# Reordering TensorE work for the mLSTM score products and the GLA state and output products, with the job table and PSUM banks adjusted

A Trainium2 kernel in raw Bass, reviewed for correctness before it was run.

## The reference

~~~python
import jax, jax.numpy as jnp
from jax import lax
import numpy as np
D_MODEL = 1024
BATCH = 1
SEQ = 256
DEPTH = 2
GRID_W = 64
N_MEM = 256
HEAD_DIM = 64
N_MIX_HEADS = D_MODEL // HEAD_DIM
ML_HEADS = (3 * N_MIX_HEADS) // 8
NA_HEADS = (N_MIX_HEADS - ML_HEADS) // 2
GLA_HEADS = N_MIX_HEADS - ML_HEADS - NA_HEADS
ML_DIM = ML_HEADS * HEAD_DIM
NA_DIM = NA_HEADS * HEAD_DIM
GLA_DK = HEAD_DIM // 2
GLA_KDIM = GLA_HEADS * GLA_DK
GLA_VDIM = GLA_HEADS * HEAD_DIM
D_MIX = ML_DIM + NA_DIM + GLA_VDIM
GLA_RANK = 16
GLA_TAU = 16.0
NA_KH_MAX = 8
NA_KW = 16
ML_CHUNK = 128
GLA_CHUNK = 64
X_HEADS = 4
X_HEAD_DIM = D_MODEL // X_HEADS
D_FF = ((8 * D_MODEL // 3 + 127) // 128) * 128
EPS = 1e-6
IN_SIZES = (ML_DIM, ML_DIM, ML_DIM, ML_DIM, 4 * ML_HEADS,
            NA_DIM, NA_DIM, NA_DIM,
            GLA_KDIM, GLA_KDIM, GLA_VDIM, GLA_VDIM, 2 * GLA_RANK)
IN_COLS = sum(IN_SIZES)
kernel_name = 'hybrid_mlstm_natten_gla_encoder'
def rms_norm(x, g):
    xf = x.astype(jnp.float32)
    y = xf * lax.rsqrt(jnp.mean(xf * xf, axis=-1, keepdims=True) + EPS)
    return (y * g.astype(jnp.float32)).astype(x.dtype)
def head_rms_norm(h, g, n_heads):
    B, T, C = h.shape
    hh = h.reshape(B, T, n_heads, C // n_heads)
    hh = hh * lax.rsqrt(jnp.mean(hh * hh, axis=-1, keepdims=True) + EPS)
    return hh.reshape(B, T, C) * g.astype(jnp.float32)
def dwconv_centred(x, w, b):
    xp = jnp.pad(x, ((0, 0), (1, 1), (0, 0)))
    return xp[:, :-2] * w[0] + xp[:, 1:-1] * w[1] + xp[:, 2:] * w[2] + b
def to_chunks(a, L):
    B, H, T = a.shape[:3]
    return jnp.moveaxis(a.reshape((B, H, T // L, L) + a.shape[3:]), 2, 0)
def from_chunks(a):
    a = jnp.moveaxis(a, 0, 2)
    return a.reshape(a.shape[:2] + (-1,) + a.shape[4:])
def mlstm_chunkwise(q, k, v, i_pre, f_pre):
    B, H, T, d = q.shape
    L = ML_CHUNK
    logf = jax.nn.log_sigmoid(f_pre)
    xs = tuple(to_chunks(a, L) for a in (q, k, v, i_pre, logf))
    causal = jnp.tril(jnp.ones((L, L), dtype=bool))
    def step(carry, inp):
        C, n, m = carry
        qb, kb, vb, ib, fb = inp
        b = jnp.cumsum(fb, axis=-1)
        g = b[..., -1]
        D = b[..., :, None] - b[..., None, :] + ib[..., None, :]
        D = jnp.where(causal, D, -jnp.inf)
        inter = b + m[..., None]
        m_row = jnp.maximum(inter, jnp.max(D, axis=-1))
        w_inter = jnp.exp(inter - m_row)
        s = jnp.einsum('bhid,bhjd->bhij', qb, kb) * jnp.exp(D - m_row[..., None])
        num = jnp.einsum('bhij,bhje->bhie', s, vb) + w_inter[..., None] * jnp.einsum('bhid,bhde->bhie', qb, C)
        den = jnp.sum(s, axis=-1) + w_inter * jnp.einsum('bhid,bhd->bhi', qb, n)
        h = num / jnp.maximum(jnp.abs(den), jnp.exp(-m_row))[..., None]
        tail = g[..., None] - b + ib
        m_new = jnp.maximum(g + m, jnp.max(tail, axis=-1))
        wk = jnp.exp(tail - m_new[..., None])
        decay = jnp.exp(g + m - m_new)
        C_new = decay[..., None, None] * C + jnp.einsum('bhj,bhjd,bhje->bhde', wk, kb, vb)
        n_new = decay[..., None] * n + jnp.einsum('bhj,bhjd->bhd', wk, kb)
        return (C_new, n_new, m_new), h
    init = (jnp.zeros((B, H, d, d), jnp.float32), jnp.zeros((B, H, d), jnp.float32), jnp.zeros((B, H), jnp.float32))
    _, hs = lax.scan(step, init, xs)
    return from_chunks(hs)
def gla_chunked(q, k, v, log_a):
    B, H, T, dk = q.shape
    dv = v.shape[-1]
    L = GLA_CHUNK
    xs = tuple(to_chunks(a, L) for a in (q, k, v, log_a))
    causal = jnp.tril(jnp.ones((L, L), dtype=bool))
    def step(S, inp):
        qb, kb, vb, ab = inp
        Bc = jnp.cumsum(ab, axis=2)
        Btot = Bc[:, :, -1]
        q_dec = qb * jnp.exp(Bc)
        A = jnp.einsum('bhid,bhjd->bhij', q_dec, kb * jnp.exp(-Bc))
        A = jnp.where(causal, A, 0.0)
        o = jnp.einsum('bhij,bhje->bhie', A, vb) + jnp.einsum('bhid,bhde->bhie', q_dec, S)
        k_tail = kb * jnp.exp(Btot[:, :, None, :] - Bc)
        S_new = jnp.exp(Btot)[..., None] * S + jnp.einsum('bhjd,bhje->bhde', k_tail, vb)
        return S_new, o
    _, os_ = lax.scan(step, jnp.zeros((B, H, dk, dv), jnp.float32), xs)
    return from_chunks(os_)
def neighbourhood_attention(q, k, v, rpb):
    B, T, H, d = q.shape
    rows = T // GRID_W
    kh = min(NA_KH_MAX, rows)
    qg = q.reshape(B, rows, GRID_W, H, d)
    kg = k.reshape(B, rows, GRID_W, H, d)
    vg = v.reshape(B, rows, GRID_W, H, d)
    r = jnp.arange(rows)
    row_start = jnp.clip(r - kh // 2, 0, rows - kh)
    key_rows = row_start[:, None] + jnp.arange(kh)[None, :]
    k_band = jnp.take(kg, key_rows, axis=1)
    v_band = jnp.take(vg, key_rows, axis=1)
    c = jnp.arange(GRID_W)
    col_start = jnp.clip(c - NA_KW // 2, 0, GRID_W - NA_KW)
    in_win = (c[None, :] >= col_start[:, None]) & (c[None, :] < col_start[:, None] + NA_KW)
    dr = key_rows - r[:, None] + (NA_KH_MAX - 1)
    dc = jnp.clip(c[None, :] - c[:, None], -(NA_KW - 1), NA_KW - 1) + (NA_KW - 1)
    bias = rpb.astype(jnp.float32)[:, dr[:, None, :, None], dc[None, :, None, :]]
    s = jnp.einsum('brqhd,brkwhd->bhrqkw', qg, k_band).astype(jnp.float32) * (d ** -0.5) + bias
    s = jnp.where(in_win[:, None, :], s, -jnp.inf)
    p = jax.nn.softmax(s.reshape(B, H, rows, GRID_W, kh * GRID_W), axis=-1).reshape(s.shape)
    o = jnp.einsum('bhrqkw,brkwhd->brqhd', p.astype(v.dtype), v_band)
    return o.reshape(B, T, H * d)
def hybrid_mixer(h, w_in, ml_conv_w, ml_conv_b, ml_gate_b, ml_norm_g, na_rpb,
                 gla_a_w2, gla_a_b, gla_norm_g, w_out):
    B, T, _ = h.shape
    f32 = jnp.float32
    proj = h @ w_in
    pts = []
    acc = 0
    for s_ in IN_SIZES[:-1]:
        acc += s_
        pts.append(acc)
    (ml_q, ml_k, ml_v, ml_o, ml_g, na_q, na_k, na_v,
     g_q, g_k, g_v, g_g, g_a) = jnp.split(proj, pts, axis=-1)
    def heads(a, n):
        return a.reshape(B, T, n, -1).transpose(0, 2, 1, 3).astype(f32)
    def flip(a):
        return jnp.flip(a, axis=2)
    qk = jax.nn.silu(dwconv_centred(jnp.concatenate([ml_q, ml_k], axis=-1), ml_conv_w, ml_conv_b))
    mq = heads(qk[..., :ML_DIM], ML_HEADS)
    mk = heads(qk[..., ML_DIM:], ML_HEADS) * (HEAD_DIM ** -0.5)
    mv = heads(ml_v, ML_HEADS)
    gates = ml_g.reshape(B, T, 4, ML_HEADS).astype(f32) + ml_gate_b.astype(f32)
    gates = gates.transpose(2, 0, 3, 1)
    h_f = mlstm_chunkwise(mq, mk, mv, gates[0], gates[1])
    h_b = flip(mlstm_chunkwise(flip(mq), flip(mk), flip(mv), flip(gates[2]), flip(gates[3])))
    ml_h = (h_f + h_b).transpose(0, 2, 1, 3).reshape(B, T, ML_DIM)
    ml_out = head_rms_norm(ml_h, ml_norm_g, ML_HEADS) * jax.nn.sigmoid(ml_o.astype(f32))
    na_out = neighbourhood_attention(na_q.reshape(B, T, NA_HEADS, HEAD_DIM),
                                     na_k.reshape(B, T, NA_HEADS, HEAD_DIM),
                                     na_v.reshape(B, T, NA_HEADS, HEAD_DIM), na_rpb).astype(f32)
    gq = heads(g_q, GLA_HEADS) * (GLA_DK ** -0.5)
    gk = heads(g_k, GLA_HEADS)
    gv = heads(g_v, GLA_HEADS)
    z = jnp.einsum('btzr,zrk->zbtk', g_a.reshape(B, T, 2, GLA_RANK).astype(f32), gla_a_w2.astype(f32))
    z = z + gla_a_b.astype(f32)[:, None, None, :]
    log_a = jax.nn.log_sigmoid(z) / GLA_TAU
    log_a = log_a.reshape(2, B, T, GLA_HEADS, GLA_DK).transpose(0, 1, 3, 2, 4)
    o_f = gla_chunked(gq, gk, gv, log_a[0])
    o_b = flip(gla_chunked(flip(gq), flip(gk), flip(gv), flip(log_a[1])))
    gla_h = (o_f + o_b).transpose(0, 2, 1, 3).reshape(B, T, GLA_VDIM)
    gla_out = head_rms_norm(gla_h, gla_norm_g, GLA_HEADS) * jax.nn.silu(g_g.astype(f32))
    mixed = jnp.concatenate([ml_out, na_out, gla_out], axis=-1).astype(h.dtype)
    return mixed @ w_out
def memory_cross_attention(h, mem_n, wq, wk, wv, wo):
    B, T, _ = h.shape
    M = mem_n.shape[1]
    q = (h @ wq).reshape(B, T, X_HEADS, X_HEAD_DIM)
    k = (mem_n @ wk).reshape(B, M, X_HEADS, X_HEAD_DIM)
    v = (mem_n @ wv).reshape(B, M, X_HEADS, X_HEAD_DIM)
    s = jnp.einsum('bthd,bmhd->bhtm', q, k).astype(jnp.float32) * (X_HEAD_DIM ** -0.5)
    p = jax.nn.softmax(s, axis=-1).astype(v.dtype)
    o = jnp.einsum('bhtm,bmhd->bthd', p, v).reshape(B, T, D_MODEL)
    return o @ wo
def conv_ffn(h, w_up, conv_w, conv_b, w_down):
    u = h @ w_up
    a, g = u[..., :D_FF], u[..., D_FF:]
    a = dwconv_centred(a, conv_w, conv_b)
    return (jax.nn.gelu(a) * g) @ w_down
def setup_inputs(seed: int = 0) -> dict:
    key = jax.random.key(seed)
    ks = jax.random.split(key, 26)
    f32 = jnp.float32
    def nrm(k, shape, scale):
        return jax.random.normal(k, shape, f32) * scale
    def gain(k, shape):
        return 1.0 + nrm(k, shape, 0.02)
    f_bias = jnp.linspace(3.0, 6.0, ML_HEADS, dtype=f32)
    zeros_h = jnp.zeros((ML_HEADS,), f32)
    gate_base = jnp.stack([zeros_h, f_bias, zeros_h, f_bias])
    return {
        'x': nrm(ks[0], (BATCH, SEQ, D_MODEL), 1.0),
        'mem': nrm(ks[1], (BATCH, N_MEM, D_MODEL), 1.0),
        'mix_norm_g': gain(ks[2], (DEPTH, D_MODEL)),
        'w_in': nrm(ks[3], (DEPTH, D_MODEL, IN_COLS), D_MODEL ** -0.5),
        'ml_conv_w': nrm(ks[4], (DEPTH, 3, 2 * ML_DIM), 3 ** -0.5),
        'ml_conv_b': nrm(ks[5], (DEPTH, 2 * ML_DIM), 0.02),
        'ml_gate_b': gate_base[None] + nrm(ks[6], (DEPTH, 4, ML_HEADS), 0.1),
        'ml_norm_g': gain(ks[7], (DEPTH, ML_DIM)),
        'na_rpb': nrm(ks[8], (DEPTH, NA_HEADS, 2 * NA_KH_MAX - 1, 2 * NA_KW - 1), 0.1),
        'gla_a_w2': nrm(ks[9], (DEPTH, 2, GLA_RANK, GLA_KDIM), GLA_RANK ** -0.5),
        'gla_a_b': nrm(ks[10], (DEPTH, 2, GLA_KDIM), 0.1),
        'gla_norm_g': gain(ks[11], (DEPTH, GLA_VDIM)),
        'w_out': nrm(ks[12], (DEPTH, D_MIX, D_MODEL), D_MIX ** -0.5),
        'xattn_norm_g': gain(ks[13], (DEPTH, D_MODEL)),
        'mem_norm_g': gain(ks[14], (DEPTH, D_MODEL)),
        'w_xq': nrm(ks[15], (DEPTH, D_MODEL, D_MODEL), D_MODEL ** -0.5),
        'w_xk': nrm(ks[16], (DEPTH, D_MODEL, D_MODEL), D_MODEL ** -0.5),
        'w_xv': nrm(ks[17], (DEPTH, D_MODEL, D_MODEL), D_MODEL ** -0.5),
        'w_xo': nrm(ks[18], (DEPTH, D_MODEL, D_MODEL), D_MODEL ** -0.5),
        'ffn_norm_g': gain(ks[19], (DEPTH, D_MODEL)),
        'w_up': nrm(ks[20], (DEPTH, D_MODEL, 2 * D_FF), D_MODEL ** -0.5),
        'ffn_conv_w': nrm(ks[21], (DEPTH, 3, D_FF), 3 ** -0.5),
        'ffn_conv_b': nrm(ks[22], (DEPTH, D_FF), 0.02),
        'w_down': nrm(ks[23], (DEPTH, D_FF, D_MODEL), D_FF ** -0.5),
        'final_norm_g': gain(ks[24], (D_MODEL,)),
    }
def reference(x, mem, mix_norm_g, w_in, ml_conv_w, ml_conv_b, ml_gate_b, ml_norm_g, na_rpb,
              gla_a_w2, gla_a_b, gla_norm_g, w_out, xattn_norm_g, mem_norm_g,
              w_xq, w_xk, w_xv, w_xo, ffn_norm_g, w_up, ffn_conv_w, ffn_conv_b, w_down,
              final_norm_g):
    h = x
    for l in range(DEPTH):
        h = h + hybrid_mixer(rms_norm(h, mix_norm_g[l]), w_in[l], ml_conv_w[l], ml_conv_b[l],
                             ml_gate_b[l], ml_norm_g[l], na_rpb[l], gla_a_w2[l], gla_a_b[l],
                             gla_norm_g[l], w_out[l])
        h = h + memory_cross_attention(rms_norm(h, xattn_norm_g[l]), rms_norm(mem, mem_norm_g[l]),
                                       w_xq[l], w_xk[l], w_xv[l], w_xo[l])
        h = h + conv_ffn(rms_norm(h, ffn_norm_g[l]), w_up[l], ffn_conv_w[l], ffn_conv_b[l], w_down[l])
    return rms_norm(h, final_norm_g)
_drawn_inputs = setup_inputs
def setup_inputs(seed=0):
    import zlib
    import numpy as np
    out = dict(_drawn_inputs(seed))
    spreads = {}
    factors = {'ml_conv_b': 4.139,
     'ml_norm_g': 5.672,
     'na_rpb': 3.669,
     'gla_norm_g': 5.547,
     'xattn_norm_g': 8.0,
     'mem_norm_g': 8.0,
     'ffn_conv_b': 3.801,
     'final_norm_g': 8.139,
     'ffn_norm_g': 4.177}
    for name, (base, spread) in spreads.items():
        noise = np.random.default_rng([zlib.crc32(name.encode()), seed]).standard_normal(out[name].shape)
        drawn = base * np.exp(spread * noise) if base else spread * noise
        out[name] = __import__('jax').numpy.asarray(drawn.astype(out[name].dtype))
    for name, factor in factors.items():
        out[name] = (out[name] * factor).astype(out[name].dtype)
    return out
~~~

## The kernel before

This version passed the check below.

Parts that the change does not touch are left out, as marked.

~~~python
from contextlib import ExitStack
import concourse.bass as bass
from concourse import mybir
F32 = mybir.dt.float32
F32R = mybir.dt.float32r
ALU = mybir.AluOpType
ACT = mybir.ActivationFunctionType
AX = mybir.AxisListType
P = 128
DM, T, DEPTH = 1024, 256, 2
GW, DH = 64, 64
MLH, NAH, GLH = 6, 5, 5
ML, NA, GK, GV = MLH * DH, NAH * DH, GLH * 32, GLH * DH
TT, KT = T // P, DM // P
RANK, LG = 16, 64
NCH = T // LG
XH, XD = 4, 256
FF = 2816
NP = FF // 256
EPS = 1e-6
NEG = -1e30
C_V, C_O, C_G = 2 * ML, 3 * ML, 4 * ML
C_NQ = C_G + 4 * MLH
C_NK, C_NV = C_NQ + NA, C_NQ + 2 * NA
C_GQ = C_NQ + 3 * NA
C_GK = C_GQ + GK
C_GV = C_GK + GK
C_GG = C_GV + GV
C_GA = C_GG + GV
COLS = C_GA + 2 * RANK
def stream():
    def fm(m, *columns):
        return (m, 0, KT, columns)
    def tm(m, c, n):
        return [(m, k, 4, ((c, n),)) for k in (0, 4)]
    u = [fm("w_in", (C_G, 32), (C_GQ + P, 32), (C_GK + P, 32), (C_GA, 32)), fm("w_in", (C_NQ + 256, DH), (C_NK + 256, DH))]
    u += [fm("w_in", (256 * i, 256)) for i in range(3)]
    u += tm("w_in", C_V, ML)
# ... lines 39 to 50 left out
    u.append(("w_down", 2 * NP - 2, 2, ((0, DM),)))
    return u
UNITS = stream()
U = len(UNITS)
WCOLS = [sum(n for _, n in cols) for _, _, _, cols in UNITS]
SIZE = [nk * w for (_, _, nk, _), w in zip(UNITS, WCOLS)]
RING = 3
UW = 2048
assert U % RING == 0
U_V, U_XV, U_WO, U_XQ, U_XO, U_FF = 5, 23, 27, 31, 35, 39
ML_FILL = ((7, ("nq",), (7,)), (8, ("nk",), (6,)), (9, ("gq",), (7,)), (10, ("gk",), (6,)),
           (11, ("nv0", "nv1"), (7, 6)), (13, ("gv0", "gv1"), (7, 6)))
NA_FILL = ((15, ("o0", "o1"), (7, 6)), (17, ("gg0", "gg1"), (7, 6)), (19, ("xk0",), (3,)), (20, ("xk1",), (7,)),
           (21, ("xk2",), (6,)), (22, ("xk3",), (7,)), None)
WIDTH = {"nv0": NA, "gv0": GV, "o0": ML, "gg0": GV}
def unit_a(p):
    return U_FF if p == 0 else U_FF + 2 + 3 * (p - 1)
def unit_d(p):
    return U - 1 if p == NP - 1 else U_FF + 4 + 3 * p
LANDS, SLOT_DMAS = [], [0] * RING
for _u in range(U):
    SLOT_DMAS[_u % RING] += len(UNITS[_u][3])
    LANDS.append(SLOT_DMAS[_u % RING])
def events():
    j = []
    def job(name, bank, by, unit=None):
        j.append((name, bank, by, unit))
    def tm(unit, names, banks, by):
        j.append((None, None, None, unit))
        job(names[0], banks[0], by)
        job(names[1], banks[1], by, unit + 1)
    def fill(f):
        if f and len(f[1]) == 2:
            tm(f[0], f[1], f[2], "A")
        elif f:
            job(f[1][0], f[2][0], "A", f[0])
    job("par", 7, "D")
    for i in range(4):
        job(f"n1_{i}", i, "D")
    job("mix", 4, "A", 0)
    job("nqk4", 5, "A", 1)
    job("gp", 6, "D")
    job("z0", 0, "A")
    job("z1", 1, "A")
    job("qk0", 7, "D", 2)
    job("qk1", 2, "D", 3)
    job("qk2", 3, "D", 4)
    tm(U_V, ("v0", "v1"), (4, 5), "A")
    job("gt", 6, "D")
    for h in range(MLH + 1):
        if h < MLH:
            job(f"mlb{h}", 2 + h % 2, "D")
            job(f"mls{h}", h % 2, "D")
        if h:
            job(f"mlo{h - 1}", 4 + (h - 1) % 2, "A")
        if h < MLH:
            fill(ML_FILL[h])
    for h in range(NAH + 2):
        if 1 <= h <= NAH:
            job(f"nat{h - 1}", 2 + (h - 1) % 2, "A")
        if h >= 2:
            job(f"nao{h - 2}", 4 + (h - 2) % 2, "D")
        if h == 2:
            for i in range(4):
                job(f"mt_{i}", (5, 7, 2, 1)[i], "D")
        if h < NAH:
            job(f"nas{h}", h % 2, "A")
        fill(NA_FILL[h])
    job("kt0", 5, "D")
    job("kt1", 6, "D")
    for n, b in (("ga", 0), ("kv", 4)):
        for i in range(4):
            job(f"{n}{i}", b + i, "D")
    tm(U_XV, ("xv0_0", "xv0_1"), (0, 1), "A")
    for i in range(4):
        job(f"go{i}", (2, 3, 0, 1)[i], "A")
    tm(U_XV + 2, ("xv1_0", "xv1_1"), (6, 7), "A")
    for i in range(4):
        job(f"mx_{i}", i, "D")
    for n in range(2):
        tm(U_WO + 2 * n, (f"wo{n}_0", f"wo{n}_1"), (4 + 2 * n, 5 + 2 * n), "D")
    for i in range(4):
        job(f"n2_{i}", i, "D")
    for i in range(4):
        job(f"xq{i}", 4 + i, "A", U_XQ + i)
    for n, b, by in (("xs", 0, "A"), ("xt", 4, "A"), ("xo_", 0, "D")):
        for i in range(XH):
            job(f"{n}{i}", b + i, by)
    for n in range(2):
        tm(U_XO + 2 * n, (f"xw{n}_0", f"xw{n}_1"), (4 + 2 * n, 5 + 2 * n), "D")
    for i in range(4):
        job(f"n3_{i}", i, "D")
    for p in range(NP + 1):
        if p < NP:
            job(f"fa{p}", 4 + 2 * (p % 2), "D", unit_a(p))
            job(f"fg{p}", 5 + 2 * (p % 2), "D", unit_a(p) + 1)
        if 0 < p < NP:
            j.append((None, None, None, unit_d(p - 1)))
    for i in range(4):
        job(f"fd{i}", i, "D", U - 1 if i == 3 else None)
    return j
EVENTS = events()
NE = len(EVENTS)
JOBS = [(n, b, d) for n, b, d, _ in EVENTS if n]
NJ = len(JOBS)
DONE = {n: i + 1 for i, (n, _, _, _) in enumerate(EVENTS) if n}
USED = {u: i + 1 for i, (_, _, _, u) in enumerate(EVENTS) if u is not None}
assert len(USED) == U
DRAINS = {e: [n for n, _, d in JOBS if d == e] for e in "AD"}
DRAIN = {n: (e, i + 1) for e in "AD" for i, n in enumerate(DRAINS[e])}
BANK = {n: b for n, b, _ in JOBS}
def before(name):
    i = [n for n, _, _ in JOBS].index(name)
    for k in range(1, NJ + 1):
        n, b, _ = JOBS[(i - k) % NJ]
        if b == BANK[name]:
            return n, k > i
R_MIX, R_XN, R_MN, R_FN, R_MG = 0, 8, 16, 24, 32
R_CW, R_CB, R_GB = 40, 58, 64
RA = 68
RB_W, RB_B, RB = 0, 66, 88
ARENA = 7960
CHAIN = 512
def build(nc, a, out):
    with ExitStack() as ctx:
        def sb(name, shape, dt=F32):
            return ctx.enter_context(nc.sbuf_tensor(name, shape, dt))
        def sem(name):
            return ctx.enter_context(nc.semaphore(name))
# ... lines 180 to 197 left out
        mlm = sb("mlm", [P, 2, T])
        glm = sb("glm", [P, 2, TT, LG])
        bdm = sb("bdm", [P, 4, DH])
        reset = sb("reset", [P, 2 * T])
        win = sb("win", [P, GW])
# ... lines 203 to 210 left out
        with ExitStack() as early:
            qk = early.enter_context(nc.sbuf_tensor("qk", [P, 6, T], F32))
            naq = early.enter_context(nc.sbuf_tensor("naq", [P, 3, T], F32))
# ... lines 214 to 216 left out
        nak = sb("nak", [P, 3, T])
        mv = sb("mv", [P, TT, MLH, DH + 1])
        eo = sb("eo", [P, TT, ML])
        nav = sb("nav", [P, TT, NA])
        gv = sb("gv", [P, TT, GV])
        gg = sb("gg", [P, TT, GV])
        eg = sb("eg", [P, TT, GV])
# ... lines 224 to 231 left out
        gt = sb("gt", [P, TT, 2, 64])
        em = sb("em", [P, TT, 2, MLH])
        den = sb("den", [P, TT * 2 * MLH])
        hs = sb("hs", [P, 32])
        arena = sb("arena", [P, ARENA])
        used = [0]
        def carve(*shape, at=None, dt=None):
            n = 1
            for s in shape:
                n *= s
            o = used[0] if at is None else at
            used[0] = o + n
            assert used[0] <= ARENA
# ... lines 245 to 252 left out
        E = carve(2, 768, at=0)
        PT = carve(2, 768)
# ... lines 255 to 278 left out
        ps = [ctx.enter_context(nc.psum_tensor(f"bank{i}", [P, 512], F32)) for i in range(8)]
# ... lines 280 to 342 left out
        NPRM = len(prow) + 1 + 4
        def layer_base(pre, per, l, n):
            return l * per + (pre + n)
        def is_filled(eng, l, name):
            eng.wait_ge(te_done, layer_base(NE, NE, l, DONE[name]))
        def is_used(eng, l, u, back=False):
            eng.wait_ge(te_done, layer_base(0 if back else NE, NE, l, USED[u]))
        def slot_left(eng, l, u):
            is_used(eng, l, (u - RING) % U, u < RING)
        def is_drained(eng, l, name, back=False):
            e, i = DRAIN[name]
            n = len(DRAINS[e])
            eng.wait_ge(drained[e], layer_base(0 if back else n, n, l, i))
        def alone(eng):
            eng.sem_inc(waited, 1)
        block = ctx.enter_context(nc.Block())
        @block.sync
        def _(sp):
            for t in range(TT):
                sp.dma_start(h[:, t, :], a["x"][t * P:(t + 1) * P, :]).then_inc(tok_in, 16)
            with sp.Fori(0, DEPTH) as l:
# ... lines 364 to 379 left out
                sp.wait_ge(const_ready, 1)
                sp.wait_ge(te_done, layer_base(0, NE, l, DONE["par"]))
                alone(sp)
                for tile, r, n, c, src in prow:
                    sp.dma_start(tile[r:r + n, 0:c], src(lay)).then_inc(prm_in, 16)
                sp.dma_start(rowa[R_MG + 5:R_MG + 6, 64:128], a["gla_norm_g"][bass.ds(lay, 1), 0:64]).then_inc(prm_in, 16)
                for z in range(2):
                    sp.dma_start(rowa[R_GB + 2 * z:R_GB + 2 * z + 1, :],
                                 a["gla_a_b"][bass.ds(lay, 1), z, 0:P]).then_inc(prm_in, 16)
                    sp.dma_start(rowa[R_GB + 2 * z + 1:R_GB + 2 * z + 2, 0:32],
                                 a["gla_a_b"][bass.ds(lay, 1), z, P:GK]).then_inc(prm_in, 16)
                sp.wait_ge(te_done, layer_base(0, NE, l, DONE["z1"]))
                sp.wait_ge(drained["A"], layer_base(0, len(DRAINS["A"]), l, DRAIN["mix"][1]))
                alone(sp)
# ... lines 394 to 398 left out
                for u in range(2, U):
# ... lines 400 to 408 left out
                    load(u)
            sp.wait_ge(te_done, NE * DEPTH + DONE["mt_3"])
            g = a["final_norm_g"]
            sp.dma_start(memn[:, 0, :], bass.AP(g.tensor, 0, [[0, P], [1, DM]])).then_inc(gfin_in, 16)
# ... lines 413 to 417 left out
        def _(pool):
# ... lines 419 to 436 left out
            for half in range(2):
                q = slice(64 * half, 64 * half + 64)
                sel(glm[q, 0], ALU.is_ge, 0.0, 0, [[0, TT], [1, LG]], -1)
                sel(glm[q, 1], ALU.is_ge, 0.0, 0, [[0, TT], [-1, LG]], 1)
                sel(win[q, 0:48], ALU.is_ge, NEG, -63 + 8, [[1, 48]], 1)
                sel(win[q, 16:64], ALU.is_ge, NEG, 63 + 7 - 16, [[-1, 48]], -1)
            sel(bdm[:], ALU.is_ge, 0.0, 0, [[-32, 4], [0, DH]], 1)
            sel(bdm[:], ALU.is_ge, 0.0, 31, [[32, 4], [0, DH]], -1)
            for d in range(2):
                for kind in range(2):
                    sel(perm[:, kind, 32 * d:32 * d + MLH], ALU.not_equal, 1.0, -(12 * d + 6 * kind), [[-1, MLH]], 1)
            step(g.memset(reset[:].rearrange("p (c n) -> p c n", n=LG)[:, :, 0:1], 0.0))
            pool.sem_inc(const_ready, 1)
        @block.tensor
        def _(pe):
            mm = nc.tensor.matmul
            for s, n in ((lo_done, RING), (te_done, NE), (xn_ready, 9),
                         (drained["A"], len(DRAINS["A"])), (drained["D"], len(DRAINS["D"]))):
                pe.sem_inc(s, n)
            pe.wait_ge(const_ready, 1)
            with pe.Fori(0, DEPTH) as l:
                def free(name):
                    prev, back = before(name)
                    is_drained(pe, l, prev, back)
                def have(u):
                    pe.wait_ge(lo_done, layer_base(RING, U, l, u + 1))
                def split_mm(o, s_hi, s_lo, m_hi, m_lo, first, last):
                    mm(o, s_hi, m_hi, start=first, stop=False, skip_group_check=True)
                    mm(o, s_hi, m_lo, start=False, stop=False, skip_group_check=True)
                    return mm(o, s_lo, m_hi, start=False, stop=last, skip_group_check=True)
                def fm_unit(u, name, group=None):
                    free(name)
                    have(u)
                    hi = whi[:, u % RING, 0:SIZE[u]].rearrange("p (k n) -> p k n", k=KT)
                    lo = wlo[:, u % RING, 0:SIZE[u]].rearrange("p (k n) -> p k n", k=KT)
                    for f in range(WCOLS[u] // P):
                        for k in range(KT):
                            if group and f == 0 and k % 2 == 0:
                                xt_ready(f"{group}_{k // 2}")
                            cs = slice(f * P, f * P + P)
                            last = split_mm(bank(name, 2, T)[:, f, :], hi[:, k, cs], lo[:, k, cs], xhi[:, k, :], xlo[:, k, :],
                                            k == 0, k == KT - 1)
                    last.then_inc(te_done, 1)
                def tm_units(u, names, n, group=None):
                    for half in range(2):
                        have(u + half)
                        for t in range(TT):
                            if half == 0:
                                free(names[t])
                            hi = whi[:, (u + half) % RING, 0:4 * n].rearrange("p (k n) -> p k n", k=4)
                            lo = wlo[:, (u + half) % RING, 0:4 * n].rearrange("p (k n) -> p k n", k=4)
                            for k in range(4):
                                kk = 4 * half + k
                                if group and t == 0 and kk % 2 == 0:
                                    xt_ready(f"{group}_{kk // 2}")
                                s = slice(t * P, t * P + P)
                                last = split_mm(bank(names[t])[:, 0:n], xhi[:, kk, s], xlo[:, kk, s],
                                                hi[:, k, :], lo[:, k, :], kk == 0, kk == KT - 1)
                            if half or t:
                                last.then_inc(te_done, 1)
                def fill(f):
                    if f and len(f[1]) == 2:
                        tm_units(f[0], f[1], WIDTH[f[1][0]])
                    elif f:
                        fm_unit(f[0], f[1][0], "mt" if f[1][0] == "xk0" else None)
                def turn(group, src, first, between=None):
                    last_drain = {}
                    for i in range(4):
                        prev, back = before(f"{group}_{i}")
                        e, n = DRAIN[prev]
                        last_drain[e] = max(last_drain.get(e, (0, "", False)), (n, prev, back))
                    assert len({b for _, _, b in last_drain.values()}) == 1
                    for n, prev, back in last_drain.values():
                        is_drained(pe, l, prev, back)
                    for t in range(TT):
                        pe.wait_ge(xn_ready, layer_base(9, 9, l, first + t))
                        for k in range(KT):
                            last = mm(bank(f"{group}_{k // 2}", 2, T)[:, k % 2, t * P:(t + 1) * P],
                                      src[:, t, k * P:(k + 1) * P], dg[:, t, :], start=True, stop=True)
                            if t == TT - 1 and k % 2:
                                last.then_inc(te_done, 1)
                        if between and t == 0:
                            between()
                def xt_ready(name):
                    is_drained(pe, l, name)
                def parameters():
                    pe.wait_ge(prm_in, layer_base(0, 16 * NPRM, l, 16 * NPRM))
                    free("par")
                    nc.tensor.transpose(bank("par")[:, 0:RA], rowa[:, :], ident[0:RA, 0:RA])
                    nc.tensor.transpose(bank("par")[:, P:P + RB], rowb[:, :], ident[0:RB, 0:RB]).then_inc(te_done, 1)
                turn("n1", h, 1, parameters)
                fm_unit(0, "mix", "n1")
                fm_unit(1, "nqk4")
                pe.wait_ge(const_ready, 2)
                free("gp")
                is_drained(pe, l, "mix")
                mm(bank("gp")[0:64, 0:T], perm[:, 0, :], gsb[:, :], start=True, stop=True)
                mm(bank("gp")[0:64, T:2 * T], perm[:, 1, :], gsb[:, :], start=True, stop=True).then_inc(te_done, 1)
                pe.wait_ge(gate_in, layer_base(0, 16 * 3, l, 16 * 3))
                for z in range(2):
                    free(f"z{z}")
                    for d in range(2):
                        last = mm(bank(f"z{z}", 2, T)[:, d, :], w2[96:128, d, P * z:P * z + P], gaT[96:128, :], start=True, stop=True)
                    last.then_inc(te_done, 1)
                fm_unit(2, "qk0")
                fm_unit(3, "qk1")
                fm_unit(4, "qk2")
                tm_units(U_V, ("v0", "v1"), ML)
                free("gt")
                pe.wait_ge(scan_ready, layer_base(0, 1, l, 1))
                alone(pe)
                for t in range(TT):
                    nc.tensor.transpose(bank("gt", 4, P)[:, 2 * t, 0:64], gI[:, t * P:(t + 1) * P], ident[0:64, 0:64])
                    last = nc.tensor.transpose(bank("gt", 4, P)[:, 2 * t + 1, 0:64], gB[:, t * P:(t + 1) * P], ident[0:64, 0:64])
                last.then_inc(te_done, 1)
                pe.wait_ge(qk_ready, layer_base(0, 3, l, 3))
                for hh in range(MLH + 1):
                    if hh < MLH:
                        free(f"mlb{hh}")
                        for d in range(2):
                            q = 32 * d + hh
                            pick = unit_row[:, q:q + 1].broadcast_to([64, P])
                            mm(bank(f"mlb{hh}", 2, T)[:, d, :], pick, ghi[:, :], start=True, stop=False)
                            last = mm(bank(f"mlb{hh}", 2, T)[:, d, :], pick, glo[:, :], start=False, stop=True)
                        last.then_inc(te_done, 1)
                        r, j = slice(64 * (hh % 2), 64 * (hh % 2) + 64), hh // 2
                        free(f"mls{hh}")
                        for jt in range(TT):
                            last = mm(bank(f"mls{hh}", TT, T)[:, jt, :], qk[r, 3 + j, jt * P:(jt + 1) * P], qk[r, j, :], start=True, stop=True)
                        last.then_inc(te_done, 1)
                    if hh:
                        g = hh - 1
                        is_drained(pe, l, f"mls{g}")
                        free(f"mlo{g}")
                        w = PT[:, g % 2, :]
                        o = bank(f"mlo{g}")[:, 0:4 * 65].rearrange("p (t d e) -> p t d e", t=TT, d=2)
                        for t, d, src in ((0, 0, ((0, 0),)), (1, 0, ((0, 128), (1, 256))),
                                          (0, 1, ((0, 384), (1, 512))), (1, 1, ((1, 640),))):
                            for i, (jt, c) in enumerate(src):
                                last = mm(o[:, t, d, :], w[:, c:c + P], mv[:, jt, g, :], start=i == 0, stop=i == len(src) - 1)
                        last.then_inc(te_done, 1)
                    if hh < MLH:
                        fill(ML_FILL[hh])
                pe.wait_ge(bias_ready, layer_base(0, 1, l, 1))
                is_drained(pe, l, "nk")
                for hh in range(NAH + 2):
                    if 1 <= hh <= NAH:
                        g = hh - 1
                        is_drained(pe, l, f"nas{g}")
                        free(f"nat{g}")
                        for t in range(TT):
                            for jt in range(TT):
                                last = nc.tensor.transpose(bank(f"nat{g}", TT, TT, P)[:, t, jt, :], np_[:, g % 2, t, jt * P:(jt + 1) * P], ident[:])
                        last.then_inc(te_done, 1)
                    if hh >= 2:
                        g = hh - 2
                        is_drained(pe, l, f"nat{g}")
                        free(f"nao{g}")
                        for t in range(TT):
                            for jt in range(TT):
                                last = mm(bank(f"nao{g}")[:, t * DH:(t + 1) * DH], npt[:, g % 2, t, jt, :],
                                          nav[:, jt, g * DH:(g + 1) * DH], start=jt == 0, stop=jt == 1)
                        last.then_inc(te_done, 1)
                    if hh == 2:
                        turn("mt", memn, 3)
                    if hh < NAH:
                        r, j = slice(64 * (hh % 2), 64 * (hh % 2) + 64), hh // 2
                        free(f"nas{hh}")
                        for t in range(TT):
                            o = bank(f"nas{hh}", TT, T)[:, t, :]
                            b = bt[:, hh, 2 - 2 * t:6 - 2 * t, :].rearrange("p a b -> p (a b)")
                            mm(o, flip[:], b, start=True, stop=False)
                            last = mm(o, naq[r, j, t * P:(t + 1) * P], nak[r, j, :], start=False, stop=True)
                        last.then_inc(te_done, 1)
                    fill(NA_FILL[hh])
                pe.wait_ge(qd_ready, layer_base(0, 1, l, 1))
                free("kt0")
                free("kt1")
                for d in range(2):
                    for t in range(TT):
                        last = nc.tensor.transpose(bank("kt0", 2, TT, P)[:, d, t, :], b4[:, d * 2, t * P:(t + 1) * P], ident[:])
                last.then_inc(te_done, 1)
                for d in range(2):
                    for t in range(TT):
                        last = nc.tensor.transpose(bank("kt1", 4, P)[:, 2 * d + t, 0:32], b4[0:32, d * 2 + 1, t * P:(t + 1) * P], ident[0:32, 0:32])
                last.then_inc(te_done, 1)
                for i in range(4):
                    free(f"ga{i}")
                    for hh in ([0, 4] if i == 0 else [i]):
                        lane, r = (0, slice(32 * hh, 32 * hh + 32)) if hh < 4 else (1, slice(0, 32))
                        for d in range(2):
                            for c in range(NCH):
                                q = slice(64 * (c % 2), 64 * (c % 2) + 64)
                                cc = slice(c * LG, c * LG + LG)
                                last = mm(bank(f"ga{i}", 2, 2, TT, LG)[q, hh // 4, d, c // 2, :], b3[r, 2 * d + lane, cc], b2[r, 2 * d + lane, cc],
                                          start=True, stop=True, skip_group_check=True)
                    last.then_inc(te_done, 1)
                is_drained(pe, l, "kt1")
                for i, lst in enumerate((((0, 0), (0, 2)), ((0, 1), (1, 3)), ((1, 2),), ((1, 1),))):
                    free(f"kv{i}")
                    n = 0
                    for d, c in lst:
                        q = slice(64 * (c % 2), 64 * (c % 2) + 64)
                        last = mm(bank(f"kv{i}", 2, T)[:, n, :], ktx[q, d, c // 2, :], gv[q, c // 2, 0:256], start=True, stop=True, skip_group_check=True)
                        n += 1
                    if i >= 2:
                        for n, (d, c) in enumerate((((0, 0), (0, 2), (1, 2)), ((0, 1), (1, 3), (1, 1)))[i - 2]):
                            q = slice(64 * (c % 2), 64 * (c % 2) + 64)
                            last = mm(bank(f"kv{i}")[0:32, 256 + n * 64:320 + n * 64], kty[q, d, c // 2, :], gv[q, c // 2, 256:320],
                                      start=True, stop=True, skip_group_check=True)
                    last.then_inc(te_done, 1)
                tm_units(U_XV, ("xv0_0", "xv0_1"), 512)
                is_drained(pe, l, "ga3")
                pe.wait_ge(state_ready, layer_base(0, 1, l, 1))
                for i in range(4):
                    t, par = i // 2, i % 2
                    c = 2 * t + par
                    q = slice(64 * par, 64 * par + 64)
                    cc = slice(c * LG, c * LG + LG)
                    free(f"go{i}")
                    o = bank(f"go{i}")
                    first = True
                    for d in range(2):
                        n = c if d == 0 else NCH - 1 - c
                        if n:
                            mm(o[q, 0:256], b2[:, 2 * d, cc], st[:, d, n - 1, 0:256], start=first, stop=False, skip_group_check=True)
                            mm(o[q, 256:320], b2[0:32, 2 * d + 1, cc], st[0:32, d, n - 1, 256:320], start=False, stop=False, skip_group_check=True)
                            first = False
                    for d in range(2):
                        for hh in range(GLH):
                            last = mm(o[q, hh * DH:(hh + 1) * DH], at[q, hh, d, t, :], gv[q, t, hh * DH:(hh + 1) * DH],
                                      start=False, stop=d == 1, skip_group_check=True)
                    last.then_inc(te_done, 1)
                tm_units(U_XV + 2, ("xv1_0", "xv1_1"), 512)
                pe.wait_ge(xn_ready, layer_base(9, 9, l, 5))
                for i in range(4):
                    free(f"mx_{i}")
                    for kk in range(2):
                        for t in range(TT):
                            last = nc.tensor.transpose(bank(f"mx_{i}", 2, T)[:, kk, t * P:(t + 1) * P],
                                                       tmb[:, t, (2 * i + kk) * P:(2 * i + kk + 1) * P], ident[:])
                    last.then_inc(te_done, 1)
                for n in range(2):
                    tm_units(U_WO + 2 * n, (f"wo{n}_0", f"wo{n}_1"), 512, None if n else "mx")
                turn("n2", h, 6)
                for i in range(4):
                    fm_unit(U_XQ + i, f"xq{i}", None if i else "n2")
                for hh in range(XH):
                    is_drained(pe, l, f"xq{hh}")
                    free(f"xs{hh}")
                    for t in range(TT):
                        for kk in range(2):
                            last = mm(bank(f"xs{hh}", TT, T)[:, t, :], xq[:, 2 * hh + kk, t * P:(t + 1) * P], xk[:, 2 * hh + kk, :],
                                      start=kk == 0, stop=kk == 1)
                    last.then_inc(te_done, 1)
                for hh in range(XH):
                    pe.wait_ge(xpn_ready, layer_base(0, XH, l, hh + 1))
                    free(f"xt{hh}")
                    for t in range(TT):
                        for jt in range(TT):
                            last = nc.tensor.transpose(bank(f"xt{hh}", TT, T)[:, jt, t * P:(t + 1) * P], xp[:, hh, t, jt * P:(jt + 1) * P], ident[:])
                    last.then_inc(te_done, 1)
                for hh in range(XH):
                    is_drained(pe, l, f"xt{hh}")
                    free(f"xo_{hh}")
                    for f in range(2):
                        for jt in range(TT):
                            last = mm(bank(f"xo_{hh}", 2, T)[:, f, :], xv[:, jt, hh * XD + f * P:hh * XD + (f + 1) * P], xpt[:, hh, jt, :],
                                      start=jt == 0, stop=jt == 1)
                    last.then_inc(te_done, 1)
                for n in range(2):
                    tm_units(U_XO + 2 * n, (f"xw{n}_0", f"xw{n}_1"), 512, None if n else "xo")
                turn("n3", h, 8)
                for p in range(NP + 1):
                    if p < NP:
                        fm_unit(unit_a(p), f"fa{p}", None if p else "n3")
                        fm_unit(unit_a(p) + 1, f"fg{p}")
                    if p:
# ... lines 715 to 720 left out
                        for n in range(2):
                            for t in range(TT):
                                if g == 0:
                                    free(f"fd{2 * n + t}")
                                for k in range(2):
                                    s = slice(t * P, t * P + P)
                                    last = split_mm(bank(f"fd{2 * n + t}"), fhi[:, g % 2, k, s], flo[:, g % 2, k, s],
                                                    hi[:, k, n * 512:(n + 1) * 512], lo[:, k, n * 512:(n + 1) * 512],
                                                    g == 0 and k == 0, g == NP - 1 and k == 1)
                                if g == NP - 1 or (n, t) == (1, 1):
                                    last.then_inc(te_done, 1)
        @block.scalar
        def _(act):
            A = nc.scalar.activation
            def square(src, n, t):
                c = slice(512 * n, 512 * n + 512)
                return A(tmb[:, t, c], src[:, t, c], ACT.Square, accum_out=ss[:, t, n:n + 1])
            def table(f):
                A(spare[:, :], eps[:, :], f)
            def mean_part(t):
                return A(ss[:, t, 0:1], ss[:, t, 0:1], ACT.Identity, scale=1.0 / DM, bias=eps[:, :])
            def root(t):
                return A(rt[:, t:t + 1], ss[:, t, 1:2], ACT.Sqrt, scale=1.0 / DM, bias=ss[:, t, 0:1])
            def rms(src, ready, link):
                for n in range(2):
                    for t in range(TT):
                        ready(n, t)
                        link(square(src, n, t))
                        if n:
                            root(t).then_inc(rstd_ready, 1)
                        else:
                            link(mean_part(t))
            act.wait_ge(const_ready, 1)
            for t in range(TT):
                act.dma_start(memn[:, t, :], a["mem"][t * P:(t + 1) * P, :]).then_inc(mem_in, 16)
            with act.Fori(0, DEPTH) as l:
# ... lines 757 to 779 left out
                def fill(f):
                    if not f:
                        return
                    for i, nm in enumerate(f[1]):
                        split_hi(f[0] + i + 3)
                        is_filled(act, l, nm)
                        b = bank(nm)
                        b2T = bank(nm, 2, T)
                        t = int(nm[-1]) if len(f[1]) == 2 else 0
                        if nm == "gq":
                            drain(A(gq[:, 0, :], b2T[:, 0, :], ACT.Copy, scale=32 ** -0.5))
# ... lines 791 to 849 left out
                for i in range(3):
                    is_drained(act, l, f"qk{i}")
                    A(qe[:, 2 * i:2 * i + 2, :], qk[:, 2 * i:2 * i + 2, :], ACT.Tanh, scale=0.5).then_inc(tanh_ready, 1)
                for t in range(TT):
                    split_hi(U_V + t + 3)
# ... lines 855 to 890 left out
                def head_root(v, i):
                    act.wait_ge(hsum_ready, layer_base(0, 2, l, i))
                    A(v, v, ACT.Sqrt, scale=1.0 / DH, bias=eps[:, :]).then_inc(hroot_ready, 1)
                head_root(hs[:, 0:12], 1)
                for t in range(TT):
# ... lines 896 to 961 left out
        def _(dve):
            V = nc.vector
# ... lines 964 to 967 left out
            with dve.Fori(0, DEPTH) as l:
# ... lines 969 to 1050 left out
                for i in range(3):
                    dve.wait_ge(tanh_ready, layer_base(0, 3, l, i + 1))
                    y = qk[:, 2 * i:2 * i + 2, :]
                    stt(y, qe[:, 2 * i:2 * i + 2, :], 1.0, y, ALU.add, ALU.mult).then_inc(qk_ready, 1)
                split_lo(8)
                is_filled(dve, l, "gt")
                V.tensor_copy(gt[:].rearrange("p t k c -> p (t k) c"), bank("gt", 4, P)[:, :, 0:64]).then_inc(drained["D"], 1)
                is_drained(dve, l, "gt")
                for hh in range(MLH):
# ... lines 1060 to 1069 left out
                    if hh == 4:
                        dve.wait_ge(bt_in, layer_base(0, 16 * 2 * NAH, l, 16 * 2 * NAH))
                        bv = bt[:].rearrange("p a b c -> p (a b) c")
                        tt(bv, bv, win[:].rearrange("p (o c) -> p o c", o=1).broadcast_to([P, 6 * NAH, GW]), ALU.min).then_inc(bias_ready, 1)
                    dve.wait_ge(e_ready, layer_base(0, MLH, l, hh + 1))
                    is_filled(dve, l, f"mls{hh}")
                    s = bank(f"mls{hh}", TT, T)
# ... lines 1077 to 1081 left out
                    if hh == 0:
# ... lines 1083 to 1086 left out
                        V.tensor_tensor_scan(bc[:, 0:512], reset[:], la[:, 0:512], 0.0, ALU.mult, ALU.add)
                        V.tensor_tensor_scan(bc[:, 1023:511:-1], reset[:], la[:, 1023:511:-1], 0.0, ALU.mult, ALU.add).then_inc(bc_ready, 1)
                    split_lo(ML_FILL[hh][0] + 2 + len(ML_FILL[hh][1]))
                def head_squares(v, squares, n, nh):
# ... lines 1091 to 1103 left out
                for hh in range(NAH + 2):
# ... lines 1105 to 1115 left out
                    if hh < NAH:
                        is_filled(dve, l, f"nas{hh}")
                        V.tensor_reduce(nmax[:, 2 * hh:2 * hh + 2], bank(f"nas{hh}", TT, T), AX.X, ALU.max, negate=True).then_inc(nmax_ready, 1)
                    if hh == 1:
                        normed(1)
# ... lines 1121 to 1197 left out
                for hh in range(XH + 1):
                    if hh < XH:
                        is_filled(dve, l, f"xs{hh}")
                        V.tensor_reduce(nmax[:, 2 * hh:2 * hh + 2], bank(f"xs{hh}", TT, T), AX.X, ALU.max, negate=True).then_inc(xmax_ready, 1)
                    if hh:
                        g = hh - 1
# ... lines 1204 to 1248 left out
_INS = ["x", "mem", "mix_norm_g", "w_in", "ml_conv_w", "ml_conv_b", "ml_gate_b", "ml_norm_g", "na_rpb", "gla_a_w2",
        "gla_a_b", "gla_norm_g", "w_out", "xattn_norm_g", "mem_norm_g", "w_xq", "w_xk", "w_xv", "w_xo", "ffn_norm_g",
        "w_up", "ffn_conv_w", "ffn_conv_b", "w_down", "final_norm_g"]
def kernel(**inputs):
# ... lines 1253 to 1257 left out
    for name in _INS:
# ... lines 1259 to 1262 left out
        aps[name] = nc.dram_tensor(f"in_{name}", v.shape, mybir.dt.from_np(v.dtype), kind="ExternalInput").ap()
    out = nc.dram_tensor("out", (T, DM), F32, kind="ExternalOutput").ap()
# ... lines 1265 to 1268 left out
~~~

## The change

The change places matmuls that use opposite 64-row halves of the PE array next to each other, in different PSUM banks, so that they can overlap. The mLSTM score products of heads h and h+1 are issued as a pair on even h. The GLA `kv` and `go` products are interleaved over chunks of opposite parity. The job table is reordered to match the new TensorE order, and the `go` jobs move to banks 2 to 5.

~~~diff
--- before.py
+++ after.py
@@ -99,11 +99,13 @@
     job("gt", 6, "D")
     for h in range(MLH + 1):
         if h < MLH:
             job(f"mlb{h}", 2 + h % 2, "D")
-            job(f"mls{h}", h % 2, "D")
         if h:
             job(f"mlo{h - 1}", 4 + (h - 1) % 2, "A")
+        if h < MLH and h % 2 == 0:
+            job(f"mls{h}", 0, "D")
+            job(f"mls{h + 1}", 1, "D")
         if h < MLH:
             fill(ML_FILL[h])
     for h in range(NAH + 2):
         if 1 <= h <= NAH:
@@ -122,9 +124,9 @@
         for i in range(4):
             job(f"{n}{i}", b + i, "D")
     tm(U_XV, ("xv0_0", "xv0_1"), (0, 1), "A")
     for i in range(4):
-        job(f"go{i}", (2, 3, 0, 1)[i], "A")
+        job(f"go{i}", 2 + i, "A")
     tm(U_XV + 2, ("xv1_0", "xv1_1"), (6, 7), "A")
     for i in range(4):
         job(f"mx_{i}", i, "D")
     for n in range(2):
@@ -558,13 +560,8 @@
                             pick = unit_row[:, q:q + 1].broadcast_to([64, P])
                             mm(bank(f"mlb{hh}", 2, T)[:, d, :], pick, ghi[:, :], start=True, stop=False)
                             last = mm(bank(f"mlb{hh}", 2, T)[:, d, :], pick, glo[:, :], start=False, stop=True)
                         last.then_inc(te_done, 1)
-                        r, j = slice(64 * (hh % 2), 64 * (hh % 2) + 64), hh // 2
-                        free(f"mls{hh}")
-                        for jt in range(TT):
-                            last = mm(bank(f"mls{hh}", TT, T)[:, jt, :], qk[r, 3 + j, jt * P:(jt + 1) * P], qk[r, j, :], start=True, stop=True)
-                        last.then_inc(te_done, 1)
                     if hh:
                         g = hh - 1
                         is_drained(pe, l, f"mls{g}")
                         free(f"mlo{g}")
@@ -574,8 +571,18 @@
                                           (0, 1, ((0, 384), (1, 512))), (1, 1, ((1, 640),))):
                             for i, (jt, c) in enumerate(src):
                                 last = mm(o[:, t, d, :], w[:, c:c + P], mv[:, jt, g, :], start=i == 0, stop=i == len(src) - 1)
                         last.then_inc(te_done, 1)
+                    if hh < MLH and hh % 2 == 0:
+                        free(f"mls{hh}")
+                        free(f"mls{hh + 1}")
+                        for jt in range(TT):
+                            for x in range(2):
+                                r, j = slice(64 * x, 64 * x + 64), hh // 2
+                                last = mm(bank(f"mls{hh + x}", TT, T)[:, jt, :], qk[r, 3 + j, jt * P:(jt + 1) * P], qk[r, j, :],
+                                          start=True, stop=True)
+                                if jt:
+                                    last.then_inc(te_done, 1)
                     if hh < MLH:
                         fill(ML_FILL[hh])
                 pe.wait_ge(bias_ready, layer_base(0, 1, l, 1))
                 is_drained(pe, l, "nk")
@@ -631,43 +638,52 @@
                                 last = mm(bank(f"ga{i}", 2, 2, TT, LG)[q, hh // 4, d, c // 2, :], b3[r, 2 * d + lane, cc], b2[r, 2 * d + lane, cc],
                                           start=True, stop=True, skip_group_check=True)
                     last.then_inc(te_done, 1)
                 is_drained(pe, l, "kt1")
-                for i, lst in enumerate((((0, 0), (0, 2)), ((0, 1), (1, 3)), ((1, 2),), ((1, 1),))):
+                for i in range(4):
                     free(f"kv{i}")
-                    n = 0
-                    for d, c in lst:
+                def kv_wide(i, n, d, c):
+                    q = slice(64 * (c % 2), 64 * (c % 2) + 64)
+                    return mm(bank(f"kv{i}", 2, T)[:, n, :], ktx[q, d, c // 2, :], gv[q, c // 2, 0:256],
+                              start=True, stop=True, skip_group_check=True)
+                kv_wide(0, 0, 0, 0)
+                kv_wide(1, 0, 0, 1)
+                kv_wide(0, 1, 0, 2).then_inc(te_done, 1)
+                kv_wide(1, 1, 1, 3).then_inc(te_done, 1)
+                kv_wide(2, 0, 1, 2)
+                kv_wide(3, 0, 1, 1)
+                for n in range(3):
+                    for i, (d, c) in ((2, ((0, 0), (0, 2), (1, 2))[n]), (3, ((0, 1), (1, 3), (1, 1))[n])):
                         q = slice(64 * (c % 2), 64 * (c % 2) + 64)
-                        last = mm(bank(f"kv{i}", 2, T)[:, n, :], ktx[q, d, c // 2, :], gv[q, c // 2, 0:256], start=True, stop=True, skip_group_check=True)
-                        n += 1
-                    if i >= 2:
-                        for n, (d, c) in enumerate((((0, 0), (0, 2), (1, 2)), ((0, 1), (1, 3), (1, 1)))[i - 2]):
-                            q = slice(64 * (c % 2), 64 * (c % 2) + 64)
-                            last = mm(bank(f"kv{i}")[0:32, 256 + n * 64:320 + n * 64], kty[q, d, c // 2, :], gv[q, c // 2, 256:320],
-                                      start=True, stop=True, skip_group_check=True)
-                    last.then_inc(te_done, 1)
+                        last = mm(bank(f"kv{i}")[0:32, 256 + n * 64:320 + n * 64], kty[q, d, c // 2, :], gv[q, c // 2, 256:320],
+                                  start=True, stop=True, skip_group_check=True)
+                        if n == 2:
+                            last.then_inc(te_done, 1)
                 tm_units(U_XV, ("xv0_0", "xv0_1"), 512)
                 is_drained(pe, l, "ga3")
                 pe.wait_ge(state_ready, layer_base(0, 1, l, 1))
                 for i in range(4):
-                    t, par = i // 2, i % 2
-                    c = 2 * t + par
-                    q = slice(64 * par, 64 * par + 64)
-                    cc = slice(c * LG, c * LG + LG)
                     free(f"go{i}")
-                    o = bank(f"go{i}")
-                    first = True
-                    for d in range(2):
-                        n = c if d == 0 else NCH - 1 - c
-                        if n:
-                            mm(o[q, 0:256], b2[:, 2 * d, cc], st[:, d, n - 1, 0:256], start=first, stop=False, skip_group_check=True)
-                            mm(o[q, 256:320], b2[0:32, 2 * d + 1, cc], st[0:32, d, n - 1, 256:320], start=False, stop=False, skip_group_check=True)
-                            first = False
-                    for d in range(2):
-                        for hh in range(GLH):
-                            last = mm(o[q, hh * DH:(hh + 1) * DH], at[q, hh, d, t, :], gv[q, t, hh * DH:(hh + 1) * DH],
-                                      start=False, stop=d == 1, skip_group_check=True)
-                    last.then_inc(te_done, 1)
+                def rows(c):
+                    return slice(64 * (c % 2), 64 * (c % 2) + 64)
+                def cols(c):
+                    return slice(c * LG, c * LG + LG)
+                carried = [(d, c, c if d == 0 else NCH - 1 - c) for d in range(2) for c in ((1, 2, 3), (0, 1, 2))[d]]
+                begun = set()
+                for d, c, n in carried:
+                    mm(bank(f"go{c}")[rows(c), 0:256], b2[:, 2 * d, cols(c)], st[:, d, n - 1, 0:256],
+                       start=c not in begun, stop=False, skip_group_check=True)
+                    begun.add(c)
+                for d, c, n in carried:
+                    mm(bank(f"go{c}")[rows(c), 256:320], b2[0:32, 2 * d + 1, cols(c)], st[0:32, d, n - 1, 256:320],
+                       start=False, stop=False, skip_group_check=True)
+                for d in range(2):
+                    for hh in range(GLH):
+                        for c in range(NCH):
+                            last = mm(bank(f"go{c}")[rows(c), hh * DH:(hh + 1) * DH], at[rows(c), hh, d, c // 2, :],
+                                      gv[rows(c), c // 2, hh * DH:(hh + 1) * DH], start=False, stop=d == 1, skip_group_check=True)
+                            if d == 1 and hh == GLH - 1:
+                                last.then_inc(te_done, 1)
                 tm_units(U_XV + 2, ("xv1_0", "xv1_1"), 512)
                 pe.wait_ge(xn_ready, layer_base(9, 9, l, 5))
                 for i in range(4):
                     free(f"mx_{i}")
~~~

## The check

The check is the build for the chip, then a run in the instruction-level simulator with its race detector on. The run must end, and the outputs must be finite and agree with the reference within bounds. The ways it can end:

A. it passes
B. a data race: two accesses to the same memory (SBUF, PSUM or DRAM) that nothing orders, a PSUM bank conflict among them
C. a semaphore race: a wait that different increments can meet, or an increment or clear that is not ordered with a wait and can change what the wait sees
D. deadlock or hang: instructions wait on each other for ever, whether the build finds the cycle, the simulator stops, or the run times out
E. NaN or inf turns up in an output or on the way
F. wrong values: finite, but they differ from the reference by more than the check allows
G. a read of memory that was never written or still holds another tile's data, or an access out of bounds
H. the build refuses the kernel: no space, an operand or instruction that the hardware rules do not allow, or a check of the builder such as low-precision accumulation
I. the chip stops the program with an error

## The review, before the run

**Drain numbering for mLSTM (least trusted).** `EVENTS` has two roles. `DONE` numbers TensorE completions. `DRAINS = {e: [n for n, _, d in JOBS if d == e] ...}` also numbers the drains of ACT and DVE, and `is_drained` waits on that number. The job order must therefore match both the TensorE order and the draining engine's program order.

The new TensorE order matches: `mlb0, mls0, mls1, nq, mlb1, mlo0, nk, mlb2, mlo1, mls2, mls3, ...`. The two `te_done` increments at `if jt:` come in the order mls{hh}, mls{hh+1}.

The VectorE loop has no diff hunk. It is `for hh in range(MLH)`, with `dve.wait_ge(e_ready, ... hh + 1)` and then `is_filled(dve, l, f"mls{hh}")`. Its score product needs head hh's exponentials, which need head hh's `mlb`. The drain order therefore stays mlb0, mls0, mlb1, mls1, and so on.

Counted from the drain of `gt`:

| job | number in table | real position |
|---|---|---|
| mlb0 | 1 | 1 |
| mls0 | 2 | 2 |
| mls1 | 3 | 4 |
| mlb1 | 4 | 3 |
| mls3 / mlb3 | 7 / 8 | 8 / 7 |
| mls5 / mlb5 | 11 / 12 | 12 / 11 |

Every odd head is swapped. There are two consequences.

1. A wait for mlb1 now asks for 4, and the fourth increment is mls1. The ACT code that makes `e_ready` is not shown. The visible sibling `is_drained(act, l, f"qk{i}")` followed by `tanh_ready` suggests that ACT waits with `is_drained` on `mlb{hh}` before the exponential. If so, ACT waits for count 4 before giving `e_ready` 2. DVE stands at count 3 and cannot get past its wait for `e_ready` 2. This is a cycle in the first layer at head 1. TensorE then stops at `free("mlb3")`, which also asks for 4.

2. `is_drained(pe, l, "mls1")` before `mlo1` asks for 3, which mlb1 meets. TensorE may read `PT[:, 1, :]` before DVE writes it. `free("mls3")` has the same short count, so bank 1 may be overwritten before DVE has read mls1. If ACT uses a separate semaphore, no cycle forms and this is a plain data race. In the cycle case DVE never performs the conflicting access, but `mlo1` still reads stale or unwritten arena bytes.

No other visible wait repairs this. `free("mlo1")` looks at v1 (ACT) and `free("mlb2")` looks at mlb0.

**mls bank reuse, even heads.** `free("mls2")` asks for mls0 at 2, which is correct. The first pair waits for z0 and z1, also correct.

**kv.** All four banks are freed first. The (bank, slot, d, c) list equals the old one, and the increments come in the order kv0, kv1, kv2, kv3. Each product is a single `start=True` matmul on its own columns, so cleared bits do no harm. Safe.

**go.** Banks 2 to 5 follow ga2, ga3, kv0 and kv1, all drained by DVE. `mx_0..3` then follow xv0_0, xv0_1, go0 and go1; wo0 follows go2 and go3. `xv1` keeps banks 6 and 7. All pass through `free`.

`begun` gives each bank exactly one starting matmul: c = 1, 2, 3 at d = 0 and c = 0 at d = 1. It comes before any other write to that bank. The Trainium skill's PSUM page says a start clears the bits over the whole bank in the written quadrants, so columns 256:320 are then overwritten and later adds accumulate. The final increments run c = 0 to 3. Safe.

**Opposite row halves.** Each neighbouring pair that uses opposite halves goes to different banks, which avoids the same-bank row-tile conflict that page warns of.

**`turn` assertion.** n2 still follows mx in banks 0 to 3, and n3 still follows xo. Both hold.

**Shapes, dtypes, numerics.** Operand slices are unchanged. Only the issue order of the matmuls differs, which is harmless to the numerics.

The failure is in the drain numbering. Its first form depends on the unseen ACT wait, and the qk pattern favours the cycle.

A 3%, B 20%, C 2%, D 61%, E 6%, F 3%, G 4%, H 1%, I 0%

Forecast: D.

## The result

The version read memory that it had not written, or went out of bounds.

~~~text
RuntimeError: Attempt to read data for sbuf tensor arena (id: 61) accessed memory that's uninitialized
~~~

## The repair

A later version passed the same check. Against the failing version:

~~~diff
--- before.py
+++ after.py
@@ -153,18 +153,21 @@
     return j
 EVENTS = events()
 NE = len(EVENTS)
 JOBS = [(n, b, d) for n, b, d, _ in EVENTS if n]
 NJ = len(JOBS)
 DONE = {n: i + 1 for i, (n, _, _, _) in enumerate(EVENTS) if n}
 USED = {u: i + 1 for i, (_, _, _, u) in enumerate(EVENTS) if u is not None}
 assert len(USED) == U
 DRAINS = {e: [n for n, _, d in JOBS if d == e] for e in "AD"}
+for _h in range(1, MLH, 2):
+    DRAINS["D"].remove(f"mls{_h}")
+    DRAINS["D"].insert(DRAINS["D"].index(f"mlb{_h}") + 1, f"mls{_h}")
 DRAIN = {n: (e, i + 1) for e in "AD" for i, n in enumerate(DRAINS[e])}
 BANK = {n: b for n, b, _ in JOBS}
 def before(name):
     i = [n for n, _, _ in JOBS].index(name)
     for k in range(1, NJ + 1):
         n, b, _ = JOBS[(i - k) % NJ]
         if b == BANK[name]:
             return n, k > i
 R_MIX, R_XN, R_MN, R_FN, R_MG = 0, 8, 16, 24, 32
~~~

## Why

**The fault.** `DRAINS = {e: [n for n, _, d in JOBS if d == e] for e in "AD"}` takes each drainer's numbering from the job table. `is_drained` turns that number into a semaphore wait. The change moved `mls{h + 1}` in the table up beside `mls{h}`, which is right for TensorE, where the two score products are now issued together. VectorE's loop `for hh in range(MLH)` was not changed, and it still drains one head at a time. The product of head hh follows `dve.wait_ge(e_ready, layer_base(0, MLH, l, hh + 1))`.

Counted from the drain of `gt`, in the first layer:

- Table: mlb0 = 1, mls0 = 2, mls1 = 3, mlb1 = 4.
- VectorE's real order: mlb0, mls0, mlb1, mls1.

**How the message comes about.** In trip hh = 2, TensorE has g = 1 and runs `is_drained(pe, l, f"mls{g}")`, which asks for 3. The third increment is mlb1's, and VectorE has not yet written head 1's weights.

No other wait holds TensorE back:

- `free("mlo1")` looks at bank 5's previous job, v1, drained by ACT.
- `free("mlb2")` looks at mlb0.
- `free("nk")`, in the trip before, looks at `gt`.

TensorE then reads `w = PT[:, g % 2, :]`, which is `PT[:, 1, :]`. `PT = carve(2, 768)` lies in `arena`, the tensor the tool names. Head 0 uses `PT[:, 0, :]`, so head 1 is the head loop's first user of the other half. The message fits this read in the first layer, if no other carve of `arena`, most of which are left out, had written those bytes earlier.

**Why not another case first.** If ACT waits for `is_drained` on mlb1, it asks for 4 while VectorE stands at 3 and cannot get past its wait for `e_ready` 2. That would be a cycle. TensorE's read of `PT` needs only count 3, so it is still reached before everything stops. `free("mls3")` would also pass early, but it comes after `mlo1` in code order and guards PSUM, not `arena`.

**The repair.** These lines put the drain numbers back in VectorE's order:

- `DRAINS["D"].remove(f"mls{_h}")`
- `DRAINS["D"].insert(DRAINS["D"].index(f"mlb{_h}") + 1, f"mls{_h}")`

mlb1 becomes 3 and mls1 becomes 4; heads 3 and 5 are corrected in the same way. `EVENTS`, `DONE` and `JOBS` keep the new TensorE order, and the length of `DRAINS["D"]` is unchanged, so the per-layer base stays right. This is a cure: `mlo1` now waits for the increment of the instruction that writes its operand, `free("mls3")` for the one that reads its bank, and waits on odd `mlb` jobs stop asking for one too many.

The repaired version passes with the pairing, the `kv` and `go` interleaving and the new `go` banks still in place, so none of those is at fault.

**Not settled.** The message names `arena` but not the instruction. The ACT code that gives `e_ready` is left out, so whether a hang would have followed is open (not run).

## On a chip

Yes, by the code: the semaphore count would release the `mlo1` matmul early on a chip too, and it could multiply whatever bytes `PT[:, 1, :]` held, giving wrong values with no error if the run then ends; if ACT does wait for 4 on mlb1, the run would hang instead. The Trainium skill's architecture overview says the engines run in parallel and that unsynchronised access to the same memory is a real hazard; no chip run is shown.

## The review in hindsight

The review named the cause, including the swapped numbers and the early `mlo1` read, but chose D and gave G 4%.

The step that went wrong is its ranking of the two consequences. It wrote "In the cycle case DVE never performs the conflicting access, but `mlo1` still reads stale or unwritten arena bytes", and then forecast the cycle anyway. In a simulator run a hang shows once nothing more can move. `mlo1` in trip hh = 2 needs only count 3, which is reached before VectorE stops. The review's own stopping place for TensorE, `free("mlb3")`, belongs to trip hh = 3, after that read in code order. The unseen ACT wait therefore does not put a hang first: with it or without it, the unwritten read is reachable before any hang.

"If ACT uses a separate semaphore, no cycle forms and this is a plain data race" also passed over the first layer. By the message, the bytes read had never been written, and the simulator refuses such a read. `PT = carve(2, 768)` and `w = PT[:, g % 2, :]` showed that head 1 is the first user of its half in the head loop.

Its checks of `kv`, `go`, the banks and `begun` agree with the repaired version passing.

## What to carry to other kernels

When one table numbers the work of several engines, moving an entry for one engine can renumber the waits on another engine's count. Recount each engine's increments in its own program order against the table. When one wrong number makes some waits too late and others too early, follow each engine to its first stop before naming the symptom: here a read released too early was reported, and no hang was. On the first trip a read released too early can meet memory that nothing has written yet.
